# A change to a kernel

A Trainium2 kernel in Tile for eight cores. Each change is traced through the code before it is run; then its result is given, and at the end why.

## The inputs

From the reference program:

~~~python
D_MODEL = 1024
BATCH = 1
SEQ = 512
DEPTH = 2
HEAD_DIM = 64
N_MIX_HEADS = D_MODEL // HEAD_DIM
A_Q_HEADS = N_MIX_HEADS // 2
A_KV_HEADS = 2
B_Q_HEADS = N_MIX_HEADS - A_Q_HEADS
B_KV_HEADS = 2
MIX_WIDTH = (A_Q_HEADS + B_Q_HEADS) * HEAD_DIM
QA_W = A_Q_HEADS * HEAD_DIM
KVA_W = A_KV_HEADS * HEAD_DIM
QB_W = B_Q_HEADS * HEAD_DIM
KVB_W = B_KV_HEADS * HEAD_DIM
IN_WIDTH = QA_W + 2 * KVA_W + QB_W + 2 * KVB_W
SPLITS = [QA_W, QA_W + KVA_W, QA_W + 2 * KVA_W, QA_W + 2 * KVA_W + QB_W,
          QA_W + 2 * KVA_W + QB_W + KVB_W]
BLOCK = 128
WINDOW = 128
GRID_W = 64
ROPE_THETA = 10000.0
ROPE_FREQS = HEAD_DIM // 4
PEER_HEADS = 8
PEER_NKEYS = 128
PEER_EXPERTS = PEER_NKEYS * PEER_NKEYS
PEER_DKEY = 256
PEER_TOPK = 16
PEER_CHUNK = 128
DEEPNORM_ALPHA = (2.0 * DEPTH) ** 0.25
DEEPNORM_BETA = (8.0 * DEPTH) ** -0.25
LN_EPS = 1e-5
RMS_EPS = 1e-6
NEG_INF = -1e30
kernel_name = 'hymba_axial_window_peer_encoder'
_drawn_inputs = setup_float32
def setup_float32(seed: int = 0) -> dict:
    key = jax.random.key(0)
    ks = jax.random.split(key, 24)
    L, D = DEPTH, D_MODEL
    beta = DEEPNORM_BETA
    def nrm(k, shape, std):
        return jax.random.normal(k, shape, jnp.float32) * std
    x = nrm(ks[0], (BATCH, SEQ, D), 1.0)
    ln_in_g = 1.0 + nrm(ks[1], (D,), 0.02)
    ln_in_b = nrm(ks[2], (D,), 0.02)
    col_scale = jnp.concatenate([
        jnp.ones((QA_W + KVA_W,), jnp.float32), jnp.full((KVA_W,), beta, jnp.float32),
        jnp.ones((QB_W + KVB_W,), jnp.float32), jnp.full((KVB_W,), beta, jnp.float32)])
    w_in = nrm(ks[3], (L, D, IN_WIDTH), D ** -0.5) * col_scale
    qn_g = 1.0 + nrm(ks[4], (L, HEAD_DIM), 0.02)
    kn_g = 1.0 + nrm(ks[5], (L, HEAD_DIM), 0.02)
    sink = nrm(ks[6], (L, B_Q_HEADS), 0.5)
    gn_a_g = 1.0 + nrm(ks[7], (L, QA_W), 0.02)
    gn_b_g = 1.0 + nrm(ks[8], (L, QB_W), 0.02)
    w_o = nrm(ks[9], (L, MIX_WIDTH, D), beta * MIX_WIDTH ** -0.5)
    ln1_g = 1.0 + nrm(ks[10], (L, D), 0.02)
    ln1_b = nrm(ks[11], (L, D), 0.02)
    peer_wq = nrm(ks[12], (L, D, PEER_HEADS * PEER_DKEY), D ** -0.5)
    peer_keys = nrm(ks[13], (L, PEER_HEADS, 2, PEER_NKEYS, PEER_DKEY // 2), (PEER_DKEY // 2) ** -0.5)
    peer_u = nrm(ks[14], (L, PEER_EXPERTS, D), D ** -0.5)
    peer_v = nrm(ks[15], (L, PEER_EXPERTS, D), beta * (PEER_HEADS * PEER_TOPK) ** -0.5)
    ln2_g = 1.0 + nrm(ks[16], (L, D), 0.02)
    ln2_b = nrm(ks[17], (L, D), 0.02)
    return {'x': x, 'ln_in_g': ln_in_g, 'ln_in_b': ln_in_b, 'w_in': w_in,
            'qn_g': qn_g, 'kn_g': kn_g, 'sink': sink, 'gn_a_g': gn_a_g, 'gn_b_g': gn_b_g,
            'w_o': w_o, 'ln1_g': ln1_g, 'ln1_b': ln1_b, 'peer_wq': peer_wq,
            'peer_keys': peer_keys, 'peer_u': peer_u, 'peer_v': peer_v,
            'ln2_g': ln2_g, 'ln2_b': ln2_b}
def setup_float32(seed=0):
    import zlib
    import numpy as np
    out = dict(_drawn_inputs(seed))
    spreads = {}
    factors = {'qn_g': 8.0,
     'kn_g': 8.0,
     'sink': 8.0,
     'gn_a_g': 6.721,
     'gn_b_g': 8.0,
     'peer_wq': 2.685,
     'peer_keys': 2.678,
     'peer_u': 2.948,
     'peer_v': 2.681}
    for name, (base, spread) in spreads.items():
        noise = np.random.default_rng([zlib.crc32(name.encode()), seed]).standard_normal(out[name].shape)
        drawn = base * np.exp(spread * noise) if base else spread * noise
        out[name] = __import__('jax').numpy.asarray(drawn.astype(out[name].dtype))
    for name, factor in factors.items():
        out[name] = (out[name] * factor).astype(out[name].dtype)
    return out
def setup_inputs():
    return {k: jnp.asarray(v).astype(jnp.bfloat16) for k, v in setup_float32(0).items()}
~~~

## The kernel

This version passes the check below. Parts that the changes do not touch are left out, as marked.

~~~python
import numpy as np
import ml_dtypes
import concourse.bass as bass
import concourse.tile as tile
from concourse import mybir
ALL = ("core_a", "core_b", "hbm")
F32 = mybir.dt.float32
BF = mybir.dt.bfloat16
FH = mybir.dt.float16
I32 = mybir.dt.int32
ALU = mybir.AluOpType
AF = mybir.ActivationFunctionType
AX = mybir.AxisListType
# ... lines 14 to 17 left out
NCAND = [16, 8, 5, 4, 3, 2, 2, 2, 1, 1, 1, 1, 1, 1, 1, 1]
OFF = [sum(NCAND[:i]) for i in range(16)]
NC = sum(NCAND)
# ... lines 21 to 24 left out
        "peer_v": (None, ALL, None),
    }
def _tables():
    bf = ml_dtypes.bfloat16
    t = {}
    t["ident"] = np.eye(128).astype(bf)
    t["ones"] = np.full((128, 128), 1.0 / 1024.0, np.float32)
    blk = np.zeros((128, 128), np.float32)
    blk[:64, :64] = 1.0 / 64
    blk[64:, 64:] = 1.0 / 64
    t["blk"] = blk.astype(bf)
    rot = np.zeros((128, 128), np.float32)
    for base in range(0, 128, 32):
        for f in range(16):
# ... lines 39 to 46 stand in the diff
        for j in range(NCAND[i]):
            code[OFF[i] + j] = 16 * i + j
    t["code"] = np.tile(code, (128, 4))
    inv = (10000.0 ** (-np.arange(16, dtype=np.float64) / 16)).astype(np.float32)
    tok = np.arange(512)
    pos = np.stack([tok // 64, tok % 64], -1).astype(np.float32)
    cs = np.zeros((8, 128, 2, 64), np.float32)
    for p in range(128):
        d = p % 64
        ang = (pos[:, d // 32] * inv[d % 16]).astype(np.float32)
        cs[:, p, 0, :] = np.cos(ang).reshape(8, 64)
        cs[:, p, 1, :] = np.sin(ang).reshape(8, 64)
    t["cs"] = cs
    dist = np.abs(tok[:, None] - tok[None, :]).astype(np.float32)
    D = np.where(dist <= 128, -dist, np.float32(-1e30)).reshape(8, 64, 512)
    t["dist"] = np.concatenate([D, D], 1).astype(bf)
    sl = np.zeros((128, 4, 2, 64), np.float32)
    for g in range(4):
        for h2 in range(2):
            kv, c = g // 2, g % 2
            h = kv * 4 + 2 * c + h2
# ... lines 68 to 73 stand in the diff
    V, S, P, T, Y = nc.vector, nc.scalar, nc.gpsimd, nc.tensor, nc.sync
    out = outs[0]
    tabs = _tables()
    dr = {}
    for k, a in tabs.items():
        dr[k] = nc.inline_tensor(a, name="ktab_" + k)
    pid = nc.sync.partition_id()
    from contextlib import ExitStack
    with ExitStack() as es:
# ... lines 83 to 162 stand in the diff
            for kv in range(2):
                for ab in range(2):
                    r0 = ab * 512 + kv * 256
                    Y.dma_start(out=w[64 * kv:64 * kv + 64, 4 * ab:4 * ab + 4, :],
                                in_=ins["w_o"][l, r0:r0 + 256].rearrange("(i d) n -> d i n", d=64))
            W["wo"] = w
        def load_wq(l):
            w = wp.tile([128, 8, 2048], BF, tag="wq", name="wq")
            for h in range(4):
# ... lines 172 to 195 stand in the diff
            for m in range(8):
                ut = wp.tile([128, 2, 8, 128], BF, tag=f"ut{m}", name="ut")
# ... lines 198 to 204 stand in the diff
                        S.copy(out=dst, in_=src)
                    else:
                        V.tensor_copy(out=dst, in_=src)
                W["uT"].append(ut)
        def load_v(l):
            W["v"] = []
            for m in range(8):
                v = wp.tile([128, 2, 1024], BF, tag=f"v{m}", name="v")
# ... lines 213 to 222 stand in the diff
            V.tensor_tensor(out=m2[:], in0=mean[:], in1=mean[:], op=ALU.mult)
            var = sb.tile([128, 64], F32, tag="var", name="var")
            V.tensor_tensor(out=var[:], in0=mv[:, 64:128], in1=m2[:], op=ALU.subtract)
# ... lines 226 to 245 stand in the diff
        def rms_rope(src, n, gcol, dst, nm):
# ... lines 247 to 260 stand in the diff
            t1 = sb.tile([128, n * 64], F32, tag="t1" + nm, name="t1")
            P.tensor_tensor(out=v3(t1[:]), in0=v3(qn[:]), in1=cosb, op=ALU.mult)
            t2 = sb.tile([128, n * 64], F32, tag="rr" + nm, name="t2")
            V.tensor_tensor(out=v3(t2[:]), in0=v3(rp[:, 0:n * 64]), in1=sinb, op=ALU.mult)
            V.tensor_tensor(out=dst[0], in0=t1[:], in1=t2[:], op=ALU.add)
            if len(dst) == 2:
                V.tensor_tensor(out=t2[:], in0=t2[:], in1=dst[0], op=ALU.subtract)
                V.tensor_tensor(out=dst[1], in0=t2[:], in1=t1[:], op=ALU.add)
        def attention(l, hb, hl):
            win, g = W["win"], G[l]
            hs = [hb] if hl is None else [hb, hl]
            nh = 8 * len(hs)
            hk = [(h[:, k, :], k) for h in hs for k in range(8)]
            def mtile(dst, lo):
# ... lines 275 to 278 left out
                for kv in range(2):
                    c0 = lo[1] + 256 * kv + 64 * lo[2]
                    for n, (h, k) in enumerate(hk):
                        T.matmul(dst[64 * kv:64 * kv + 64], lhsT=win[:, k, c0:c0 + 64], rhs=h, start=(n == 0), stop=(n == nh - 1))
            pk = ps(name="pk")
            mtile(pk[:, 0:64], ("kv", 512))
            mtile(pk[:, 64:128], ("kv", 1280))
            pv = ps(name="pv")
            for ab, lo in ((0, 640), (1, 1408)):
                for n, (h, k) in enumerate(hk):
                    T.matmul(pv[0:64, 128 * ab:128 * ab + 128], lhsT=h, rhs=win[:, k, lo:lo + 128], start=(n == 0), stop=(n == nh - 1))
            prec = 1 if hl is None else 2
            nk = 1 + prec
            kT = sb.tile([128, nk, 64], FH, tag="kT", name="kT")
            vs = sb.tile([64, 256], FH, tag="vs", name="vs")
# ... lines 294 to 301 stand in the diff
                cc.wait_inc(cc.sems[0], i1, acquire=[kall[:]])
                cc.wait_inc(cc.sems[1], i2, acquire=[vall[:]])
            pqa, pqb = ps(name="pqa"), ps(name="pqb")
            for i in range(4):
# ... lines 306 to 360 stand in the diff
        def out_proj(oT, hf):
            pm = ps(name="pm")
            for dt in range(8):
                for k in range(8):
                    T.matmul(pm[:, 64 * dt:64 * dt + 64], lhsT=W["wo"][:, k, 128 * dt:128 * dt + 128], rhs=oT[:, k, :], start=(k == 0), stop=(k == 7))
            st = new_stat()
            V.scalar_tensor_tensor(out=st[:, :, 0, :], in0=hf[:], scalar=ALPHA, in1=pm[:].rearrange("p (k t) -> p k t", k=8), op0=ALU.mult, op1=ALU.add)
            return st
        def routing(hb):
            wq, keysT = W["wq"], W["keysT"]
            qp = sb.tile([128, 16, 64], FH, tag="qp", name="qp")
            for half in range(2):
                pq = ps(name="pq")
                for j in range(8):
                    hp = 8 * half + j
                    for k in range(8):
                        T.matmul(pq[:, 64 * j:64 * j + 64], lhsT=wq[:, k, 128 * hp:128 * hp + 128], rhs=hb[:, k, :], start=(k == 0), stop=(k == 7))
                S.copy(out=qp[:, 8 * half:8 * half + 8, :], in_=pq[:].rearrange("p (j t) -> p j t", j=8))
            sx = sb.tile([128, 8, 128], F32, tag="sx", name="sx")
            tt = sb.tile([128, 8, 16], F32, tag="tt", name="tt")
            for half in range(2):
                pscore = ps(name="pscore")
                for gg in range(2):
                    gq = 2 * half + gg
                    for h2 in range(2):
                        for p_ in range(2):
                            hp = (2 * gq + h2) * 2 + p_
# ... lines 388 to 394 stand in the diff
                    V.max(out=tt[:, a, 8:16], in_=sx[:, a, :])
            ni = sb.tile([128, 8, 16], I32, tag="ni", name="ni")
            V.tensor_scalar(out=ni[:], in0=tt[:].bitcast(I32), scalar1=127, scalar2=None, op0=ALU.bitwise_and)
            nf = sb.tile([128, 4, 2, 16], FH, tag="nf", name="nf")
            P.tensor_copy(out=nf[:].rearrange("p g a k -> p (g a) k"), in_=ni[:])
            t4 = tt[:].rearrange("p (g a) k -> p g a k", a=2)
            cand = sb.tile([128, 4, NC], F32, tag="cand", name="cand")
            for i, j, n in ((0, 1, 16), (1, 2, 8), (2, 3, 5), (3, 4, 4), (4, 5, 3), (5, 8, 2), (8, 16, 1)):
                m = j - i
                V.tensor_tensor(out=cand[:, :, OFF[i]:OFF[i] + m * n].rearrange("p g (m n) -> p g m n", m=m),
# ... lines 405 to 411 stand in the diff
            for gq in range(4):
                V.max(out=top[:, gq, 0:8], in_=cx[:, gq, :])
                V.match_replace(out=cy[:, gq, :], in_to_replace=top[:, gq, 0:8], in_values=cx[:, gq, :], imm_value=-3.0e38)
                V.max(out=top[:, gq, 8:16], in_=cy[:, gq, :])
            ci = sb.tile([128, 2, 4, 16], I32, tag="ci", name="ci")
            V.tensor_scalar(out=ci[:, 0], in0=top[:].bitcast(I32), scalar1=240, scalar2=4, op0=ALU.bitwise_and, op1=ALU.logical_shift_right)
            V.tensor_scalar(out=ci[:, 1], in0=top[:].bitcast(I32), scalar1=15, scalar2=None, op0=ALU.bitwise_and)
            cf = sb.tile([128, 2, 64], FH, tag="cf", name="cf")
            V.tensor_copy(out=cf[:], in_=ci[:].rearrange("p a g k -> p a (g k)"))
# ... lines 421 to 461 stand in the diff
                for pc in range(4):
                    cc.wait_inc(cc.sems[pc], incs[pc], acquire=[gb_[:, 1, pc].rearrange("p r i t -> p r (i t)")])
            return gb_
        def gather_h(hb):
            hall = sb.tile([128, 8, 8, 64], FH, tag="hall", name="hall")
            with tc.collective(replica_groups=GROUPS, shared_outs=[hall[:]], sems=1) as cc:
                inc = cc.remote_dma_broadcast_einops(hall[:].rearrange("p r k t -> p r (k t)"), hb[:].rearrange("p k t -> p (k t)"),
                                                     remote_sem=cc.sems[0], repeat="R p f -> S p R f")
                cc.wait_inc(cc.sems[0], inc, acquire=[hall[:]])
            return hall
        def u_stage(hall):
            acts = wp.tile([128, 16, 512], FH, tag="wo", name="acts")
            for i in range(16):
                pa = ps(name="pa")
# ... lines 476 to 479 left out
        def v_stage(acts, gbuf):
# ... lines 481 to 485 left out
            for pc in range(2):
                fs = wp.tile([128, 8, 4, 64], FH, tag=f"ut{pc}", name="fs")
                for dq in range(4):
# ... lines 489 to 492 left out
                    cpy = V.tensor_copy if dq % 2 else S.copy
                    cpy(out=fs[:, :, dq, :], in_=pf[:].rearrange("p (s t) -> p s t", s=8))
                f = wp.tile([128, 8, 4, 64], FH, tag=f"ut{2 + pc}", name="fr")
                with tc.collective(replica_groups=GROUPS, shared_outs=[f[:]], sems=1) as cc:
                    inc = cc.remote_dma_broadcast_einops(f[:].rearrange("p r k t -> p r (k t)"), fs[:].rearrange("p s k t -> p s (k t)"),
                                                         remote_sem=cc.sems[0], rearrange="R p S f -> S p R f")
                    cc.wait_inc(cc.sems[0], inc, acquire=[f[:]])
                fr.append(f)
            return fr
        def combine(fr, hf):
            st = new_stat()
            for pc in range(2):
                pf = ps(name="pfs")
                for r in range(8):
                    T.matmul(pf[:, 0:256], lhsT=ident_h[:], rhs=fr[pc][:, r].rearrange("p k t -> p (k t)"), start=(r == 0), stop=(r == 7))
# ... lines 508 to 516 stand in the diff
        st = new_stat()
# ... lines 518 to 545 stand in the diff
        with tc.collective(replica_groups=GROUPS, shared_outs=[za[:]], sems=1) as cc:
            inc = cc.remote_dma_broadcast_einops(za[:], zs[:], remote_sem=cc.sems[0], repeat="R p f -> S p R f")
            cc.wait_inc(cc.sems[0], inc, acquire=[za[:]])
        Y.dma_start(out=out[0].rearrange("(r t) d -> t r d", t=64), in_=za[:])
~~~

## The check

Each version is built for the chip and then run in the instruction-level simulator with its race detector on. The run must end, and the outputs must be finite and agree with the reference within bounds. A version can fail by a data race, a semaphore race, a deadlock, NaN or inf, wrong values, a read of memory that it has not written, or a refusal by the build. The simulator fills memory that was never written with NaN and refuses most reads of bytes that still belong to an earlier tile. Tile gives a tile its slot at its first write; tiles of one tag take their slots in the order in which the code first writes them, while other ready work may be reordered; a deadlock over slots is found when the kernel is built.

## Change 1, to the kernel above

~~~diff
--- before.py
+++ after.py
@@ -39,8 +39,8 @@
             rot[base + 16 + f, base + f] = -1.0
             rot[base + f, base + 16 + f] = 1.0
     t["rot"] = rot
-    t["iota"] = np.tile(np.arange(128, dtype=np.float32), (128, 1)).astype(bf)
-    t["iota16"] = np.tile(np.arange(16, dtype=np.float32), (128, 1)).astype(bf)
+    t["iorep"] = np.tile(np.repeat(np.arange(128), 8), (128, 1)).astype(np.float16)
+    t["rkrep"] = np.tile(np.repeat(np.arange(16), 64), (128, 1)).astype(np.float16)
     t["idx"] = np.tile(np.arange(128, dtype=np.int32), (128, 1))
     code = np.zeros((NC,), np.int32)
     for i in range(16):
@@ -68,6 +68,12 @@
             for r in range(2):
                 sl[64 * r + np.arange(64), g, h2, np.arange(64)] = 2.0 ** (-(h + 1.0))
     t["slope"] = sl.reshape(128, 512).astype(bf)
+    sel = np.zeros((128, 128), np.float32)
+    sel[0, :64] = 1
+    sel[1, 64:] = 1
+    t["pk16"] = np.concatenate([t.pop("ident"), t.pop("blk"), sel.astype(bf), t.pop("slope")], 1)
+    t["pk32"] = np.concatenate([t.pop("ones"), t.pop("rot"), t.pop("idx").view(np.float32), t.pop("code").view(np.float32)], 1)
+    t["pkh"] = np.concatenate([t.pop("iorep"), t.pop("rkrep")], 1)
     return t
 def kernel(tc, ins, outs):
     nc = tc.nc
@@ -83,80 +89,88 @@
         cp = es.enter_context(tc.sbuf_pool(name="const", bufs=1))
         wp = es.enter_context(tc.sbuf_pool(name="w", bufs=1))
         sb = es.enter_context(tc.sbuf_pool(name="sb", bufs=1))
+        ov = es.enter_context(tc.sbuf_pool(name="ov", bufs=1))
         pp = es.enter_context(tc.psum_pool(name="ps", bufs=1))
-        def ps(dt=F32, n=512, tag="ps", bufs=6, name="ps"):
+        def ps(dt=F32, n=512, tag="ps", bufs=4, name="ps"):
             return pp.tile([128, n], dt, tag=tag, bufs=bufs, name=name)
         xs = sb.tile([64, 1024], BF, tag="xz", name="xs")
         Y.dma_start(out=xs[:], in_=ins["x"][0])
-        def ctab(k, shape, dt):
-            tl = cp.tile(shape, dt, name="c_" + k)
-            Y.dma_start(out=tl[:], in_=dr[k][:])
-            return tl
+        pk16 = cp.tile([128, 896], BF, name="pk16")
+        Y.dma_start(out=pk16[:], in_=dr["pk16"][:])
+        ident, blk, selm, slope = pk16[:, 0:128], pk16[:, 128:256], pk16[:, 256:384], pk16[:, 384:896]
+        pk32 = cp.tile([128, 384 + 4 * NC], F32, name="pk32")
+        S.dma_start(out=pk32[:], in_=dr["pk32"][:])
+        ones, rot = pk32[:, 0:128], pk32[:, 128:256]
+        idxt, codet = pk32[:, 256:384].bitcast(I32), pk32[:, 384:384 + 4 * NC].bitcast(I32)
         eps_ln = cp.tile([128, 1], F32, name="eps_ln")
         V.memset(eps_ln[:], LN_EPS)
         eps_rms = cp.tile([128, 1], F32, name="eps_rms")
         V.memset(eps_rms[:], RMS_EPS)
+        def act_exp():
+            S.preload_act_table_set("natural_log_exp_and_others")
         def rsqrt(dst, src, eps):
             S.activation(out=dst, in_=src, func=AF.Ln, bias=eps[:])
             S.activation(out=dst, in_=dst, func=AF.Exp, scale=-0.5)
-        ident = ctab("ident", [128, 128], BF)
-        ident_h = cp.tile([128, 128], FH, name="ident_h")
-        P.tensor_copy(out=ident_h[:], in_=ident[:])
-        ones = ctab("ones", [128, 128], F32)
-        def gb(nm, src):
-            tl = cp.tile([128, 8], BF, name="g_" + nm)
-            Y.dma_start(out=tl[:], in_=src.rearrange("(k p) -> p k", p=128), allow_slow_non_contiguous=True)
-            return tl
-        gin = gb("lig", ins["ln_in_g"])
-        bin_ = gb("lib", ins["ln_in_b"])
+        act_exp()
+        rows = cp.tile([128, 128], BF, name="rows")
+        P.memset(rows[:], 0.0)
+        COL = {}
+        r0 = 0
+        for k in ("ln_in_g", "ln_in_b"):
+            S.dma_start(out=rows[r0:r0 + 8, :], in_=ins[k].rearrange("(k p) -> k p", p=128))
+            COL[k] = r0
+            r0 += 8
+        for k in ("ln1_g", "ln1_b", "ln2_g", "ln2_b"):
+            S.dma_start(out=rows[r0:r0 + 16, :], in_=ins[k].rearrange("l (k p) -> (l k) p", p=128))
+            COL[k] = r0
+            r0 += 16
+        for l in range(2):
+            for ab, k in enumerate(("gn_a_g", "gn_b_g")):
+                S.dma_start(out=rows[r0:r0 + 4, :].rearrange("i (v d) -> i v d", v=2), in_=ins[k][l].rearrange("(v i d) -> i v d", v=2, i=4))
+                COL[k, l] = r0
+                r0 += 4
+        for k in ("qn_g", "kn_g"):
+            for hh in range(2):
+                S.dma_start(out=rows[r0:r0 + 2, 64 * hh:64 * hh + 64], in_=ins[k][:, :])
+            COL[k] = r0
+            r0 += 2
+        sks = cp.tile([2, 2, 4], BF, name="sks")
+        S.dma_start(out=sks[:], in_=ins["sink"].rearrange("l (g h) -> h l g", h=2), allow_slow_non_contiguous=True)
         W = {}
         def load_win(l):
             w = wp.tile([128, 8, 1536], BF, tag="win", name="win")
-            for h in range(2):
-                Y.dma_start(out=w[:, 4 * h:4 * h + 4, :], in_=ins["w_in"][l, 512 * h:512 * h + 512].rearrange("(k p) n -> p k n", p=128))
+            for h in range(4):
+                Y.dma_start(out=w[:, 2 * h:2 * h + 2, :], in_=ins["w_in"][l, 256 * h:256 * h + 256].rearrange("(k p) n -> p k n", p=128))
             W["win"] = w
         load_win(0)
-        blk = ctab("blk", [128, 128], BF)
-        blkf = cp.tile([128, 128], F32, name="blkf")
-        P.tensor_copy(out=blkf[:], in_=blk[:])
-        rot = ctab("rot", [128, 128], F32)
         cs = cp.tile([128, 2, 64], F32, name="c_cs")
         Y.dma_start(out=cs[:], in_=dr["cs"][bass.ds(pid, 1)].rearrange("o p a t -> (o p) a t"))
-        slope = ctab("slope", [128, 512], BF)
         dist = cp.tile([128, 512], BF, name="c_dist")
         Y.dma_start(out=dist[:], in_=dr["dist"][bass.ds(pid, 1)].rearrange("o p s -> (o p) s"))
-        iota = ctab("iota", [128, 128], BF)
-        iota16 = ctab("iota16", [128, 16], BF)
-        idxt = ctab("idx", [128, 128], I32)
-        codet = ctab("code", [128, 4 * NC], I32)
+        pkh = cp.tile([128, 2048], FH, name="pkh")
+        iorep, rkrep = pkh[:, 0:1024].rearrange("p (n t) -> p n t", t=8), pkh[:, 1024:2048].rearrange("p (i k) -> p i k", i=16)
+        ident_h = cp.tile([128, 128], FH, name="ident_h")
+        P.tensor_copy(out=ident_h[:], in_=ident)
+        blkf = cp.tile([128, 128], F32, name="blkf")
+        P.tensor_copy(out=blkf[:], in_=blk)
+        prow = ps(BF, 1024, tag="tp", bufs=1, name="prow")
+        T.transpose(prow[:, 0:128], rows[:], ident)
+        cols = cp.tile([128, 128], F32, name="cols")
+        V.tensor_copy(out=cols[:], in_=prow[:, 0:128])
+        psk = ps(name="psk")
+        T.matmul(psk[:, 0:8], lhsT=selm[0:2, :], rhs=sks[:].rearrange("h l g -> h (l g)"), start=True, stop=True)
+        skc = cp.tile([128, 8], F32, name="skc")
+        V.tensor_copy(out=skc[:], in_=psk[:, 0:8])
+        gin, bin_ = cols[:, COL["ln_in_g"]:COL["ln_in_g"] + 8], cols[:, COL["ln_in_b"]:COL["ln_in_b"] + 8]
         G = []
+        qng = cp.tile([128, 2], F32, name="qng")
+        V.tensor_scalar(out=qng[:], in0=cols[:, COL["qn_g"]:COL["qn_g"] + 2], scalar1=0.125, scalar2=None, op0=ALU.mult)
         for l in range(2):
-            d = {}
-            for k in ("qn_g", "kn_g"):
-                tl = cp.tile([128, 1], BF, name=f"{k}{l}")
-                for hh in range(2):
-                    Y.dma_start(out=tl[64 * hh:64 * hh + 64], in_=ins[k][l].rearrange("(d o) -> d o", o=1), allow_slow_non_contiguous=True)
-                f = cp.tile([128, 1], F32, name=f"{k}f{l}")
-                if k == "qn_g":
-                    P.tensor_scalar(out=f[:], in0=tl[:], scalar1=0.125, scalar2=None, op0=ALU.mult)
-                else:
-                    P.tensor_copy(out=f[:], in_=tl[:])
-                d[k] = f
-            gn = cp.tile([128, 8], BF, name=f"gn{l}")
-            for ab, k in enumerate(("gn_a_g", "gn_b_g")):
-                for kv in range(2):
-                    Y.dma_start(out=gn[64 * kv:64 * kv + 64, 4 * ab:4 * ab + 4],
-                                in_=ins[k][l, 256 * kv:256 * kv + 256].rearrange("(i d) -> d i", d=64), allow_slow_non_contiguous=True)
-            d["gn"] = gn
-            sk = cp.tile([128, 4], BF, name=f"sk{l}")
-            for h2 in range(2):
-                Y.dma_start(out=sk[64 * h2:64 * h2 + 64, :],
-                            in_=ins["sink"][l].rearrange("(g h) -> h g", h=2)[h2:h2 + 1, :].broadcast_to((64, 4)), allow_slow_non_contiguous=True)
-            skf = cp.tile([128, 4], F32, name=f"skf{l}")
-            P.tensor_copy(out=skf[:], in_=sk[:])
-            d["sink"] = skf
+            d = {"qn_g": qng[:, l:l + 1], "kn_g": cols[:, COL["kn_g"] + l:COL["kn_g"] + l + 1]}
+            d["gn"] = cols[:, COL["gn_a_g", l]:COL["gn_a_g", l] + 8]
+            d["sink"] = skc[:, 4 * l:4 * l + 4]
             for k in ("ln1_g", "ln1_b", "ln2_g", "ln2_b"):
-                d[k] = gb(f"{k}{l}", ins[k][l])
+                d[k] = cols[:, COL[k] + 8 * l:COL[k] + 8 * l + 8]
             G.append(d)
         def load_wo(l):
             w = wp.tile([128, 8, 1024], BF, tag="wo", name="wo")
@@ -172,24 +186,23 @@
                 Y.dma_start(out=w[:, 2 * h:2 * h + 2, :], in_=ins["peer_wq"][l, 256 * h:256 * h + 256].rearrange("(k p) n -> p k n", p=128))
             W["wq"] = w
         def load_keys(l):
-            W["keys"] = []
+            kn = wp.tile([128, 16, 128], BF, tag="v7", name="keys")
             for half in range(2):
-                kn = wp.tile([128, 8, 128], BF, tag="un", bufs=3, name="keys")
-                Y.dma_start(out=kn[:], in_=ins["peer_keys"][l, 4 * half:4 * half + 4].rearrange("h p n d -> n (h p) d"))
-                W["keys"].append(kn)
+                Y.dma_start(out=kn[:, 8 * half:8 * half + 8, :], in_=ins["peer_keys"][l, 4 * half:4 * half + 4].rearrange("h p n d -> n (h p) d"))
+            W["keys"] = kn
         def prep_keys():
             kT = wp.tile([128, 16, 128], BF, tag="keysT", name="keysT")
             for half in range(2):
                 pt = ps(BF, 1024, tag="tp", bufs=1, name="tp")
                 for j in range(8):
-                    T.transpose(pt[:, 128 * j:128 * j + 128], W["keys"][half][:, j, :], ident[:])
+                    T.transpose(pt[:, 128 * j:128 * j + 128], W["keys"][:, 8 * half + j, :], ident)
                 S.copy(out=kT[:, 8 * half:8 * half + 8, :], in_=pt[:].rearrange("p (j n) -> p j n", j=8))
             W["keysT"] = kT
         def load_u(l):
             W["u"] = []
-            for i in range(16):
-                un = wp.tile([128, 1024], BF, tag="un", bufs=3, name="un")
-                Y.dma_start(out=un[:], in_=ins["peer_u"][l, 128 * i:128 * i + 128, :])
+            for m in range(8):
+                un = wp.tile([128, 2, 1024], BF, tag=f"v{m}", name="un")
+                Y.dma_start(out=un[:], in_=ins["peer_u"][l, 256 * m:256 * m + 256, :].rearrange("(i p) d -> p i d", p=128))
                 W["u"].append(un)
         def prep_u():
             W["uT"] = []
@@ -198,7 +211,7 @@
                 for e2 in range(2):
                     pt = ps(BF, 1024, tag="tp", bufs=1, name="tp")
                     for k in range(8):
-                        T.transpose(pt[:, 128 * k:128 * k + 128], W["u"][2 * m + e2][:, 128 * k:128 * k + 128], ident[:])
+                        T.transpose(pt[:, 128 * k:128 * k + 128], W["u"][m][:, e2, 128 * k:128 * k + 128], ident)
                     dst = ut[:, e2]
                     src = pt[:].rearrange("p (k e) -> p k e", k=8)
                     if e2 == 0:
@@ -213,10 +226,12 @@
                 Y.dma_start(out=v[:], in_=ins["peer_v"][l, 256 * m:256 * m + 256, :].rearrange("(i p) d -> p i d", p=128))
                 W["v"].append(v)
         def layer_norm(st, g, b, final=False, lo=False):
-            S.activation(out=st[:, :, 1, :], in_=st[:, :, 0, :], func=AF.Square)
-            mv = ps(name="mv")
+            act_exp()
+            for h in range(2):
+                S.activation(out=st[:, 4 * h:4 * h + 4, 1, :], in_=st[:, 4 * h:4 * h + 4, 0, :], func=AF.Square)
+            mv = ps(name="mv", tag="pb", bufs=2)
             for k in range(8):
-                T.matmul(mv[:, 0:128], lhsT=ones[:], rhs=st[:, k], start=(k == 0), stop=(k == 7))
+                T.matmul(mv[:, 0:128], lhsT=ones, rhs=st[:, k], start=(k == 0), stop=(k == 7))
             mean = sb.tile([128, 64], F32, tag="mean", name="mean")
             V.tensor_copy(out=mean[:], in_=mv[:, 0:64])
             m2 = sb.tile([128, 64], F32, tag="m2", name="m2")
@@ -226,20 +241,22 @@
             rstd = sb.tile([128, 64], F32, tag="rstd", name="rstd")
             rsqrt(rstd[:], var[:], eps_ln)
             z = st[:, :, 1, :]
+            hb = sb.tile([128, 8, 64], BF if final else FH, tag="hb", bufs=2, name="hb")
+            hf = None if final else sb.tile([128, 8, 64], F32, tag="hf", name="hf")
+            hl = sb.tile([128, 8, 64], FH, tag="hl", name="hl") if lo else None
             V.tensor_tensor(out=z, in0=st[:, :, 0, :], in1=mean[:].unsqueeze(1).broadcast_to((128, 8, 64)), op=ALU.subtract)
-            V.tensor_tensor(out=z, in0=z, in1=rstd[:].unsqueeze(1).broadcast_to((128, 8, 64)), op=ALU.mult)
-            V.tensor_tensor(out=z, in0=z, in1=g[:].unsqueeze(2).broadcast_to((128, 8, 64)), op=ALU.mult)
-            bb = b[:].unsqueeze(2).broadcast_to((128, 8, 64))
-            hb = sb.tile([128, 8, 64], BF if final else FH, tag="hb", bufs=2, name="hb")
-            V.tensor_tensor(out=hb[:], in0=z, in1=bb, op=ALU.add)
-            if final:
-                return None, hb, None
-            hf = sb.tile([128, 8, 64], F32, tag="hf", name="hf")
-            P.tensor_tensor(out=hf[:], in0=z, in1=bb, op=ALU.add)
-            hl = None
-            if lo:
-                hl = sb.tile([128, 8, 64], FH, tag="hl", name="hl")
-                V.tensor_tensor(out=hl[:], in0=hf[:], in1=hb[:], op=ALU.subtract)
+            for E, k0, k1 in ((V, 0, 5), (P, 5, 8)):
+                n = k1 - k0
+                zz = st[:, k0:k1, 1, :]
+                bb = b[:, k0:k1].unsqueeze(2).broadcast_to((128, n, 64))
+                E.tensor_tensor(out=zz, in0=zz, in1=rstd[:].unsqueeze(1).broadcast_to((128, n, 64)), op=ALU.mult)
+                E.tensor_tensor(out=zz, in0=zz, in1=g[:, k0:k1].unsqueeze(2).broadcast_to((128, n, 64)), op=ALU.mult)
+                E.tensor_tensor(out=hb[:, k0:k1], in0=zz, in1=bb, op=ALU.add)
+                if not final:
+                    P.tensor_tensor(out=hf[:, k0:k1], in0=zz, in1=bb, op=ALU.add)
+                if lo:
+                    V.tensor_tensor(out=zz, in0=zz, in1=hb[:, k0:k1], op=ALU.subtract)
+                    V.tensor_tensor(out=hl[:, k0:k1], in0=zz, in1=bb, op=ALU.add)
             return hf, hb, hl
         def new_stat():
             return sb.tile([128, 8, 2, 64], F32, tag="st", name="st")
@@ -247,14 +264,14 @@
             exact = len(dst) == 2
             sq = sb.tile([128, n * 64], F32 if exact else BF, tag="sq" + nm if n == 1 else "eq", name="sq")
             S.activation(out=sq[:], in_=src, func=AF.Square)
-            ss = ps(name="ss")
-            T.matmul(ss[:, 0:n * 64], lhsT=blkf[:] if exact else blk[:], rhs=sq[:], start=True, stop=True)
+            ss = ps(name="ss", tag="pb", bufs=2)
+            T.matmul(ss[:, 0:n * 64], lhsT=blkf[:] if exact else blk, rhs=sq[:], start=True, stop=True)
             r = sb.tile([128, n * 64], F32, tag="rr" + nm, name="rr")
             rsqrt(r[:], ss[:, 0:n * 64], eps_rms)
             qn = sb.tile([128, n * 64], F32, tag="qn" + nm, name="qn")
-            V.scalar_tensor_tensor(out=qn[:], in0=src, scalar=gcol[:], in1=r[:], op0=ALU.mult, op1=ALU.mult)
-            rp = ps(name="rp")
-            T.matmul(rp[:, 0:n * 64], lhsT=rot[:], rhs=qn[:], start=True, stop=True)
+            V.scalar_tensor_tensor(out=qn[:], in0=src, scalar=gcol, in1=r[:], op0=ALU.mult, op1=ALU.mult)
+            rp = ps(name="rp", tag="pb", bufs=2)
+            T.matmul(rp[:, 0:n * 64], lhsT=rot, rhs=qn[:], start=True, stop=True)
             v3 = lambda a: a.rearrange("p (n t) -> p n t", n=n)
             cosb = cs[:, 0, :].unsqueeze(1).broadcast_to((128, n, 64))
             sinb = cs[:, 1, :].unsqueeze(1).broadcast_to((128, n, 64))
@@ -294,8 +311,8 @@
             rms_rope(pk[:, 0:64], 1, g["kn_g"], [kT[:, 1 + i] for i in range(prec)], "k")
             S.copy(out=kT[:, 0], in_=pk[:, 64:128])
             S.copy(out=vs[:], in_=pv[0:64, 0:256])
-            kall = sb.tile([128, 8, nk, 64], FH, tag="kall", name="kall")
-            vall = sb.tile([128, 4, 256], FH, tag="vall", name="vall")
+            kall = ov.tile([128, 8, nk, 64], FH, tag="kall", name="kall", offset=0)
+            vall = ov.tile([128, 4, 256], FH, tag="vall", name="vall", offset=3072)
             with tc.collective(replica_groups=GROUPS, shared_outs=[kall[:], vall[:]], sems=2) as cc:
                 i1 = cc.remote_dma_broadcast_einops(kall[:].rearrange("p r a t -> p r (a t)"), kT[:].rearrange("p a t -> p (a t)"), remote_sem=cc.sems[0], repeat="R p f -> S p R f")
                 i2 = cc.remote_dma_broadcast_einops(vall[:], vs[:], remote_sem=cc.sems[1], repeat="R (j i) c -> S (R i) j c", sizes={"j": 4, "i": 16})
@@ -306,55 +323,72 @@
                 mtile(pqa[:, 64 * i:64 * i + 64], ("q", 0, i))
             for i in range(4):
                 mtile(pqb[:, 64 * i:64 * i + 64], ("q", 768, i))
-            qT = sb.tile([128, nk, 256], FH, tag="qT", name="qT")
+            qT = ov.tile([128, nk, 256], FH, tag="qT", name="qT", offset=10240)
             rms_rope(pqa[:, 0:256], 4, g["qn_g"], [qT[:, 1 + i, :] for i in range(prec)], "q")
             S.activation(out=qT[:, 0, :], in_=pqb[:, 0:256], func=AF.Copy, scale=0.125)
             po = ps(name="po", tag="po", bufs=1)
-            for ab in (1, 0):
-                for kv in range(2):
-                    for c in range(2):
-                        gi = kv * 2 + c
-                        pr = slice(64 * kv, 64 * kv + 64)
-                        sc = ps(name="sc")
-                        prods = [(0, 0)] if ab else [(1, 1), (1, 2), (2, 1)] if prec == 2 else [(1, 1)]
-                        for n, (qi, ki) in enumerate(prods):
-                            T.matmul(sc[:], lhsT=qT[pr, qi, 128 * c:128 * c + 128], rhs=kall[pr, :, ki, :], start=(n == 0), stop=(ab == 0 and n == len(prods) - 1))
-                        if ab:
-                            T.matmul(sc[:], lhsT=slope[pr, 128 * gi:128 * gi + 128], rhs=dist[pr, :], start=False, stop=True)
-                        m = sb.tile([128, 1], F32, tag="m", bufs=4, name="m")
-                        V.tensor_reduce(out=m[:], in_=sc[:], axis=AX.X, op=ALU.max, negate=True)
-                        den = sb.tile([128, 1], F32, tag="den", bufs=4, name="den")
-                        if ab:
-                            m2 = sb.tile([128, 1], F32, tag="mm2", bufs=4, name="mm2")
-                            V.scalar_tensor_tensor(out=m2[:], in0=g["sink"][:, gi:gi + 1], scalar=-1.0, in1=m[:], op0=ALU.mult, op1=ALU.min)
-                            m = m2
-                            es_ = sb.tile([128, 1], F32, tag="es", bufs=4, name="es")
-                            S.activation(out=es_[:], in_=g["sink"][:, gi:gi + 1], func=AF.Exp, bias=m[:])
-                        p = sb.tile([128, 4, 8, 16], FH, tag="p", bufs=3, name="p")
-                        S.activation(out=p[:].rearrange("q j r i -> q r j i"), in_=sc[:].rearrange("q (r j i) -> q r j i", r=8, j=4),
-                                     func=AF.Exp, bias=m[:], accum_out=den[:])
-                        if ab:
-                            V.tensor_tensor(out=den[:], in0=den[:], in1=es_[:], op=ALU.add)
-                        rd = sb.tile([128, 1], F32, tag="rd", bufs=4, name="rd")
-                        V.reciprocal(out=rd[:], in_=den[:])
-                        dg = sb.tile([128, 128], FH, tag="dg", bufs=2, name="dg")
-                        V.tensor_scalar(out=dg[:], in0=ident_h[:], scalar1=rd[:], scalar2=None, op0=ALU.mult)
-                        pt = ps(name="pt")
-                        for j in range(4):
-                            T.matmul(pt[:, 128 * j:128 * j + 128], lhsT=p[:, j].rearrange("q r i -> q (r i)"), rhs=dg[:], start=True, stop=True)
-                        pT = sb.tile([128, 4, 128], FH, tag="pT", bufs=2, name="pT")
-                        cpy = V.tensor_copy if gi % 2 else S.copy
-                        cpy(out=pT[:], in_=pt[:].rearrange("s (j q) -> s j q", j=4))
-                        for j in range(4):
-                            T.matmul(po[pr, 256 * ab + 128 * c:256 * ab + 128 * c + 128],
-                                     lhsT=vall[:, j, 128 * ab + 64 * kv:128 * ab + 64 * kv + 64], rhs=pT[:, j, :], start=(j == 0), stop=(j == 3))
+            grp = [(ab, kv, c) for ab in (0, 1) for kv in range(2) for c in range(2)]
+            scs, pts = {}, {}
+            def scores(ab, kv, c):
+                gi = kv * 2 + c
+                pr = slice(64 * kv, 64 * kv + 64)
+                sc = ps(name="sc")
+                prods = [(0, 0)] if ab == 0 else [(1, 1), (1, 2), (2, 1)] if prec == 2 else [(1, 1)]
+                for n, (qi, ki) in enumerate(prods):
+                    T.matmul(sc[:], lhsT=qT[pr, qi, 128 * c:128 * c + 128], rhs=kall[pr, :, ki, :], start=(n == 0), stop=(ab == 1 and n == len(prods) - 1))
+                if ab == 0:
+                    T.matmul(sc[:], lhsT=slope[pr, 128 * gi:128 * gi + 128], rhs=dist[pr, :], start=False, stop=True)
+                scs[ab, gi] = sc
+            def soft(ab, kv, c):
+                gi = kv * 2 + c
+                sc = scs[ab, gi]
+                m = sb.tile([128, 1], F32, tag="m", bufs=4, name="m")
+                V.tensor_reduce(out=m[:], in_=sc[:], axis=AX.X, op=ALU.max, negate=True)
+                den = sb.tile([128, 1], F32, tag="den", bufs=4, name="den")
+                if ab == 0:
+                    m2 = sb.tile([128, 1], F32, tag="mm2", bufs=4, name="mm2")
+                    V.scalar_tensor_tensor(out=m2[:], in0=g["sink"][:, gi:gi + 1], scalar=-1.0, in1=m[:], op0=ALU.mult, op1=ALU.min)
+                    m = m2
+                    es_ = sb.tile([128, 1], F32, tag="es", bufs=4, name="es")
+                    S.activation(out=es_[:], in_=g["sink"][:, gi:gi + 1], func=AF.Exp, bias=m[:])
+                p = ov.tile([128, 4, 8, 16], FH, tag="p", bufs=3, name="p", offset=5120)
+                S.activation(out=p[:].rearrange("q j r i -> q r j i"), in_=sc[:].rearrange("q (r j i) -> q r j i", r=8, j=4),
+                             func=AF.Exp, bias=m[:], accum_out=den[:])
+                if ab == 0:
+                    V.tensor_tensor(out=den[:], in0=den[:], in1=es_[:], op=ALU.add)
+                rd = sb.tile([128, 1], F32, tag="rd", bufs=4, name="rd")
+                V.reciprocal(out=rd[:], in_=den[:])
+                dg = sb.tile([128, 128], FH, tag="dg", bufs=2, name="dg")
+                V.tensor_scalar(out=dg[:], in0=ident_h[:], scalar1=rd[:], scalar2=None, op0=ALU.mult)
+                pts[ab, gi] = (p, dg)
+            def values(ab, kv, c):
+                gi = kv * 2 + c
+                pr = slice(64 * kv, 64 * kv + 64)
+                p, dg = pts[ab, gi]
+                pt = ps(name="pt", tag="pb", bufs=2)
+                for j in range(4):
+                    T.matmul(pt[:, 128 * j:128 * j + 128], lhsT=p[:, j].rearrange("q r i -> q (r i)"), rhs=dg[:], start=True, stop=True)
+                pT = ov.tile([128, 4, 128], FH, tag="pT", bufs=2, name="pT", offset=8192)
+                cpy = V.tensor_copy if gi % 2 else S.copy
+                cpy(out=pT[:], in_=pt[:].rearrange("s (j q) -> s j q", j=4))
+                for j in range(4):
+                    T.matmul(po[pr, 256 * (1 - ab) + 128 * c:256 * (1 - ab) + 128 * c + 128],
+                             lhsT=vall[:, j, 128 * (1 - ab) + 64 * kv:128 * (1 - ab) + 64 * kv + 64], rhs=pT[:, j, :], start=(j == 0), stop=(j == 3))
+            with tc.manual_schedule(engines={mybir.EngineType.PE}):
+                for n in range(len(grp) + 3):
+                    if n < len(grp):
+                        scores(*grp[n])
+                    if n >= 3:
+                        values(*grp[n - 3])
+                    if n < len(grp):
+                        soft(*grp[n])
             osq = sb.tile([128, 512], BF if hl is None else F32, tag="eq", name="osq")
             S.activation(out=osq[:], in_=po[:], func=AF.Square)
-            ss = ps(name="oss")
-            T.matmul(ss[:], lhsT=blk[:] if hl is None else blkf[:], rhs=osq[:], start=True, stop=True)
+            ss = ps(name="oss", tag="pb", bufs=2)
+            T.matmul(ss[:], lhsT=blk if hl is None else blkf[:], rhs=osq[:], start=True, stop=True)
             rs = sb.tile([128, 8, 64], F32, tag="sx", name="ors")
             rsqrt(rs[:].rearrange("p i q -> p (i q)"), ss[:], eps_rms)
-            V.tensor_tensor(out=rs[:], in0=rs[:], in1=g["gn"][:].unsqueeze(2).broadcast_to((128, 8, 64)), op=ALU.mult)
+            V.tensor_tensor(out=rs[:], in0=rs[:], in1=g["gn"].unsqueeze(2).broadcast_to((128, 8, 64)), op=ALU.mult)
             oT = sb.tile([128, 8, 64], FH, tag="oT", name="oT")
             V.tensor_tensor(out=oT[:], in0=po[:].rearrange("p (i q) -> p i q", i=8), in1=rs[:], op=ALU.mult)
             return oT
@@ -388,7 +422,7 @@
                             c0 = 256 * gg + 128 * p_
                             T.matmul(pscore[64 * h2:64 * h2 + 64, c0:c0 + 128], lhsT=qp[:, hp, :], rhs=keysT[:, hp, :], start=True, stop=True)
                 V.scalar_tensor_tensor(out=sx[:, 4 * half:4 * half + 4, :].bitcast(I32), in0=pscore[:].bitcast(I32).rearrange("p (a n) -> p a n", a=4),
-                                       scalar=-128, in1=idxt[:].unsqueeze(1).broadcast_to((128, 4, 128)), op0=ALU.bitwise_and, op1=ALU.bitwise_or)
+                                       scalar=-128, in1=idxt.unsqueeze(1).broadcast_to((128, 4, 128)), op0=ALU.bitwise_and, op1=ALU.bitwise_or)
                 for a in range(4 * half, 4 * half + 4):
                     V.max(out=tt[:, a, 0:8], in_=sx[:, a, :])
                     V.match_replace(out=sx[:, a, :], in_to_replace=tt[:, a, 0:8], in_values=sx[:, a, :], imm_value=-3.0e38)
@@ -405,7 +439,7 @@
                                 in0=t4[:, :, 1, 0:n].unsqueeze(2).broadcast_to((128, 4, m, n)),
                                 in1=t4[:, :, 0, i:j].unsqueeze(3).broadcast_to((128, 4, m, n)), op=ALU.add)
             cx = sb.tile([128, 4, NC], F32, tag="cx", name="cx")
-            V.scalar_tensor_tensor(out=cx[:].rearrange("p g c -> p (g c)").bitcast(I32), in0=cand[:].rearrange("p g c -> p (g c)").bitcast(I32), scalar=-256, in1=codet[:],
+            V.scalar_tensor_tensor(out=cx[:].rearrange("p g c -> p (g c)").bitcast(I32), in0=cand[:].rearrange("p g c -> p (g c)").bitcast(I32), scalar=-256, in1=codet,
                                    op0=ALU.bitwise_and, op1=ALU.bitwise_or)
             cy = sb.tile([128, 4, NC], F32, tag="cy", name="cy")
             top = sb.tile([128, 4, 16], F32, tag="top", name="top")
@@ -421,41 +455,47 @@
             res = sb.tile([128, 3, 64], FH, tag="res", name="res")
             ex = sb.tile([128, 4, 16], F32, tag="ex", name="ex")
             P.tensor_tensor(out=ex[:], in0=top[:], in1=top[:, :, 0:1].broadcast_to((128, 4, 16)), op=ALU.subtract)
+            act_exp()
             S.activation(out=ex[:], in_=ex[:], func=AF.Exp)
             dn = sb.tile([128, 4], F32, tag="dn", name="dn")
             V.tensor_reduce(out=dn[:], in_=ex[:], axis=AX.X, op=ALU.add)
             V.reciprocal(out=dn[:], in_=dn[:])
             P.tensor_tensor(out=res[:, 2, :].rearrange("p (g k) -> p g k", g=4), in0=ex[:], in1=dn[:].unsqueeze(2).broadcast_to((128, 4, 16)), op=ALU.mult)
+            eq = sb.tile([128, 2, 16, 64], FH, tag="sx", name="eq")
             for a in range(2):
-                eq = sb.tile([128, 64, 16], FH, tag="eq", name="eq")
-                V.tensor_tensor(out=eq[:], in0=cf[:, a, :].unsqueeze(2).broadcast_to((128, 64, 16)),
-                                in1=iota16[:].unsqueeze(1).broadcast_to((128, 64, 16)), op=ALU.is_equal)
-                e4 = eq[:].rearrange("p (g k) i -> p g k i", g=4)
-                V.tensor_tensor(out=e4, in0=e4, in1=nf[:, :, a, :].unsqueeze(2).broadcast_to((128, 4, 16, 16)), op=ALU.mult)
-                with nc.allow_low_precision("one nonzero integer below 128 per sum"):
-                    V.tensor_reduce(out=res[:, a, :], in_=eq[:], axis=AX.X, op=ALU.add)
-            ptr = ps(FH, 1024, name="ptr")
+                V.tensor_tensor(out=eq[:, a], in0=rkrep, in1=cf[:, a, :].unsqueeze(1).broadcast_to((128, 16, 64)), op=ALU.is_equal)
+                e4 = eq[:, a].rearrange("p i (g k) -> p i g k", g=4)
+                V.tensor_tensor(out=e4, in0=e4, in1=nf[:, :, a, :].rearrange("p g i -> p i g").unsqueeze(3).broadcast_to((128, 16, 4, 16)), op=ALU.mult)
+            for n in (8, 4, 2):
+                V.tensor_tensor(out=eq[:, :, 0:n], in0=eq[:, :, 0:n], in1=eq[:, :, n:2 * n], op=ALU.add)
+            V.tensor_tensor(out=res[:, 0:2, :], in0=eq[:, :, 0], in1=eq[:, :, 1], op=ALU.add)
+            ptr = ps(FH, 1024, name="ptr", tag="pb", bufs=2)
             for a in range(3):
                 for h2 in range(2):
                     pr = slice(64 * h2, 64 * h2 + 64)
                     T.transpose(ptr[pr, 64 * a:64 * a + 64], res[pr, a, :], ident_h[pr, pr])
-            rT = sb.tile([128, 3, 64], F32, tag="rT", name="rT")
+            rT = sb.tile([128, 3, 64], FH, tag="rT", name="rT")
             V.tensor_copy(out=rT[:], in_=ptr[:, 0:192].rearrange("p (a t) -> p a t", a=3))
             gb_ = wp.tile([128, 2, 4, 8, 16, 16], FH, tag="wq", name="gbuf")
             with tc.collective(replica_groups=GROUPS, shared_outs=[gb_[:, 1]], sems=4) as cc:
                 incs = []
                 for pc in range(4):
-                    for q4 in range(4):
-                        pg = ps(name="pg")
-                        for tq in range(4):
-                            t_ = pc * 16 + q4 * 4 + tq
-                            o1 = sb.tile([128, 128], FH, tag="o1", bufs=4, name="o1")
-                            o2 = sb.tile([128, 128], FH, tag="o2", bufs=4, name="o2")
-                            V.tensor_scalar(out=o1[:], in0=iota[:], scalar1=rT[:, 0, t_:t_ + 1], scalar2=None, op0=ALU.is_equal)
-                            V.tensor_scalar(out=o2[:], in0=iota[:], scalar1=rT[:, 1, t_:t_ + 1], scalar2=rT[:, 2, t_:t_ + 1], op0=ALU.is_equal, op1=ALU.mult)
-                            T.matmul(pg[:, 128 * tq:128 * tq + 128], lhsT=o2[:], rhs=o1[:], start=True, stop=True)
-                        S.copy(out=gb_[:, 0, pc].rearrange("p s i t -> p (s i) t")[:, :, 4 * q4:4 * q4 + 4],
-                               in_=pg[:].rearrange("p (t i) -> p i t", t=4))
+                    for q8 in range(2):
+                        t0 = pc * 16 + q8 * 8
+                        E = P if pc == 3 else V
+                        o1 = ov.tile([128, 128, 8], FH, tag="o1", bufs=3, name="o1", offset=0)
+                        o2 = ov.tile([128, 128, 8], FH, tag="o2", bufs=3, name="o2", offset=6144)
+                        rb = lambda a: rT[:, a, t0:t0 + 8].unsqueeze(1).broadcast_to((128, 128, 8))
+                        E.tensor_tensor(out=o1[:], in0=iorep, in1=rb(0), op=ALU.is_equal)
+                        E.tensor_tensor(out=o2[:], in0=iorep, in1=rb(1), op=ALU.is_equal)
+                        E.tensor_tensor(out=o2[:], in0=o2[:], in1=rb(2), op=ALU.mult)
+                        for q4 in range(2):
+                            pg = ps(name="pg", tag="pb", bufs=2)
+                            for tq in range(4):
+                                T.matmul(pg[:, 128 * tq:128 * tq + 128], lhsT=o2[:, :, 4 * q4 + tq], rhs=o1[:, :, 4 * q4 + tq], start=True, stop=True)
+                            c0 = 8 * q8 + 4 * q4
+                            S.copy(out=gb_[:, 0, pc].rearrange("p s i t -> p (s i) t")[:, :, c0:c0 + 4],
+                                   in_=pg[:].rearrange("p (t i) -> p i t", t=4))
                     incs.append(cc.remote_dma_broadcast_einops(
                         gb_[:, 1, pc].rearrange("p r i t -> p r (i t)"), gb_[:, 0, pc].rearrange("p s i t -> p s (i t)"),
                         remote_sem=cc.sems[pc], rearrange="R p S f -> S p R f"))
@@ -508,9 +548,8 @@
                 V.scalar_tensor_tensor(out=st[:, 4 * pc:4 * pc + 4, 0, :], in0=hf[:, 4 * pc:4 * pc + 4, :], scalar=ALPHA,
                                        in1=pf[:, 0:256].rearrange("p (k t) -> p k t", k=4), op0=ALU.mult, op1=ALU.add)
             return st
+        load_keys(0)
         load_wo(0)
-        load_keys(0)
-        load_wq(0)
         px = ps(BF, 1024, name="px")
         for k in range(8):
             T.transpose(px[:, 64 * k:64 * k + 64], xs[:, 128 * k:128 * k + 128], ident[0:64, 0:64])
@@ -518,28 +557,31 @@
         V.tensor_copy(out=st[:, :, 0, :], in_=px[:, 0:512].rearrange("p (k t) -> p k t", k=8))
         hf, hb, hl = layer_norm(st, gin, bin_, lo=True)
         for l in range(2):
+            oT = attention(l, hb, hl)
+            prep_keys()
             load_u(l)
-            oT = attention(l, hb, hl)
+            if l == 0:
+                load_wq(0)
+                Y.dma_start(out=pkh[:], in_=dr["pkh"][:])
             st = out_proj(oT, hf)
             hf, hb, hl = layer_norm(st, G[l]["ln1_g"], G[l]["ln1_b"])
-            prep_keys()
             prep_u()
             load_v(l)
+            if l == 0:
+                load_win(1)
             hall = gather_h(hb)
             gbuf = routing(hb)
             acts = u_stage(hall)
-            if l == 0:
-                load_win(1)
             fr = v_stage(acts, gbuf)
             if l == 0:
+                load_wq(1)
                 load_keys(1)
-                load_wq(1)
                 load_wo(1)
             st = combine(fr, hf)
             hf, hb, hl = layer_norm(st, G[l]["ln2_g"], G[l]["ln2_b"], final=(l == 1))
         pz = ps(BF, 1024, name="pz")
         for k in range(8):
-            T.transpose(pz[0:64, 128 * k:128 * k + 128], hb[:, k, :], ident[:])
+            T.transpose(pz[0:64, 128 * k:128 * k + 128], hb[:, k, :], ident)
         zs = sb.tile([64, 1024], BF, tag="xz", name="zs")
         V.tensor_copy(out=zs[:], in_=pz[0:64, :])
         za = wp.tile([64, 8, 1024], BF, tag="win", name="za")
~~~

### Trace

1. Inventory, in diff order.
   - Tables: `iota` and `iota16` become fp16 `iorep` and `rkrep`. The small tables are packed into `pk16`, `pk32` and `pkh`, with a new `sel`.
   - Pools: a new pool `ov`; `ps` drops from 6 to 4 buffers.
   - Constants: gains go through `rows`, one transpose and `cols`; sinks go through `sks` and a matmul.
   - Loads: `win` in four pieces; keys in tag `v7`; `un` in tags `v0` to `v7`.
   - `layer_norm`: split between V and P; `hl` computed from `zz`.
   - `rms_rope`, `oss`, `mv`, `ptr`, `pg`, `pt`: new PSUM tag `pb` with 2 buffers.
   - Attention: three-stage pipeline under `manual_schedule` for PE, with `ov` tiles at offsets.
   - Routing: `eq` laid out by rank in tag `sx`, tree sum, fp16 `rT`, one-hots for eight tokens at a time, P used for `pc == 3`.
   - Main program: loads and `prep_keys` moved.

2. Packed tables. `pk16` is 128+128+128+512 = 896 columns, as the tile says. With NC = 16+8+5+4+3+6+8 = 50, `pk32` has 384+200 columns. The slices 0:128 `ones`, 128:256 `rot`, 256:384 `idx`, 384:584 `code` follow the concatenation order. The int tables are viewed as float32, so bits are kept, and they are read back by `.bitcast(I32)`. `pkh` is 1024+1024 fp16. Each popped name is absent from later `dr` uses in the printed lines.

3. Row indices in `rows`. `ln_in_g` 0, `ln_in_b` 8, then 16, 32, 48, 64 for the four layer gains (16 rows each), `gn` from 80 (layer 0: 80, 84; layer 1: 88, 92), `qn_g` 96, `kn_g` 98, end 100.
   - The 128x128 transpose also reads rows 100 to 127. Are they written? `P.memset(rows[:], 0.0)` writes them.
   - `gn`: row `r0+i`, column 64v+d holds element 256v+64i+d. After the transpose, partition 64v+d, column i holds it, which is the removed layout. `COL["gn_a_g", l]` plus 8 takes a then b for that layer.
   - `ln1_g` row 8l+k gives `COL[k] + 8*l`. `qng` carries the 0.125 factor.

4. Sinks. `sks[h, l, g]` is `sink[l, 2g+h]`. The matmul with `selm[0:2, :]` copies row 0 to partitions 0–63 and row 1 to 64–127. That equals the removed `sk` for each half. Values multiply by 1, so they are exact.

5. PSUM. `ps` 4, `tp` 1, `po` 1, `pb` 2 make 8 banks of 2 KiB, the count the Trainium skill gives. `ptr` is 1024 fp16, which is one bank.

6. SBUF, roughly. The `w` pool holds win 24576, wo 16384, wq 32768, keysT 4096, ut 32768, v 32768: 140 KiB. `ov` ends at 12288. Constants are near 11 KiB, and the `sb` tags come to about 30 KiB in the printed lines. The sum is near 193 KiB against about 208 usable, so it does not approach the limit.

7. Tag `v7` across time. keys(0) is written, `prep_keys` reads it, `load_u(0)` writes v0..v7, `prep_u` reads, `load_v` writes, `v_stage` reads, `load_keys(1)` writes. Each write in code order follows the last read of the previous holder. The same holds for `wq` (weights, `gbuf`, weights), for `wo` (weights, `acts`, weights) and for `win` (read by `attention(0)` before `load_win(1)`). `un` row index: tile m, `e2` holds 256m+128·e2+p, matching the earlier 2m+e2.

8. First reads of moved data. `keysT` is produced by `prep_keys` before `routing`. `load_wq(0)` and the `pkh` DMA come before `routing(0)`. `pkh` is viewed earlier, but viewing reads nothing.

9. Layer norm. For k 0..5 V and for k 5..8 P scale `zz`, write `hb`, then P writes `hf`; only after that does V overwrite `zz` with `zz - hb` for `hl`. Does the overwrite reach `hf` too early? The `hf` read is traced first, so Tile makes V wait. `hl` = (z−hb)+b is the same residual. All P operands are in SBUF.

10. Attention meaning. `ab` is inverted: `ab == 0` now takes the `(0, 0)` product, slope and sink, and writes `256 * (1 - ab)` = 256, where the old `ab == 1` wrote. The value columns `128 * (1 - ab)` agree. The window matmul closes the group with `stop=True` when `ab == 0`.

11. Attention slots. Trips: n=0 to 2 issue scores and soft; n=3 issues scores(3), values(0), soft(3); n=10 issues values(7).
    - `p` has 3 slots: soft(3) needs p0, read by values(0), which is earlier in code. That closes.
    - `dg` has 2 slots: soft(2) needs dg0, whose reader values(0) is traced later, at n=3. Is this a cycle? On PE, values(0) follows scores(3). scores(3) takes the fourth `ps` slot, freed by the projection tiles, and needs nothing from soft(2). values(0) needs p0, dg0 and a `pb` slot, none from soft(2). So V's dg(2) waits and PE advances.
    - Middle trip: dg(4) waits for values(2) at n=5 after scores(5). scores(5) reuses sc1, already read by soft(1). pt(2) reuses pt(0), copied by S for gi 0. values(1) on PE in between needs V's copy of pT(1); that copy is traced before soft(4) and does not need dg(4). It is ready while dg(4) is not.
    - Last: dg(7) waits for values(5) at n=8, where no scores are issued.
    - Only PE is held to program order by the manual block, so this costs time and makes no cycle.

12. `po` accumulation. The Trainium skill's PSUM page warns that a second `first_mm` in one bank and quadrant clears the bits of an open group. The four-matmul `j` loop completes each group before the next starts, and PE order is fixed. `sc` and `pt` use other banks.

13. `ov` overlap. Attention: kall 0–3072, vall to 5120, p 3×1024 to 8192, pT to 10240, qT 1536 to 11776. Routing: o1 3×2048 to 6144, o2 to 12288. The ranges within each phase are disjoint; across phases they alias.
    - Lifetimes: attention(l) tiles are finished before `hall`, `hb` and routing, since `oT` feeds them. In layer 1, kall receives remote writes over old o1 bytes. Could a faster peer write early? It would need this core's ready signal, given in `tc.collective(... shared_outs=[kall[:], vall[:]])`. Also a peer reaches layer 1 only after receiving this core's f pieces, which depend on gbuf pieces, hence on all o1 and o2 reads here. The data flow itself orders it. How `offset=` enters the dependency tracking is not printed, so a small risk stays.

14. Routing decode. `rkrep[i, k]` = i is compared with `cf`; `e4` multiplies by nf at (g, i) broadcast over k. The tree 8, 4, 2, then 0+1 sums sixteen ranks. One nonzero integer below 128 per sum is exact in fp16. `eq` in tag `sx` is 2·16·64·2 = 4096 bytes, the size of `sx`, whose last read is the final `V.max` into `tt`, earlier.

15. One-hots. `iorep[n, t]` = n; `rb(0)` gives eight tokens. First trip t0=0, middle pc=1,q8=1 t0=24, last t0=56. `c0` = 8·q8+4·q4 covers 0, 4, 8, 12. fp16 `rT` loses nothing, since `ptr` was fp16. The matmul takes step-8 operands, which stay within the partition. P handles pc 3 with SBUF operands only. The Trainium skill does not say whether GpSimd's `is_equal` takes fp16.

16. P ordering. The `wait_inc` calls for all pieces come after all four broadcasts in code. Each send depends on the `gb_` copies, which depend on o1 and o2; no line makes P's pc 3 work depend on a wait.

17. Weighing. No index, shape, bank or lifetime fault was found. The riskiest new access is the aliased `ov` area, closed by the data flow of step 13; next is `dg` with two slots, closed by the absence of a dependence from values(n−2) on soft(n). The forecast is that the version passes, with residual doubt about `offset=` and the P compare.

Verdict before the run: it passes the check (chance of passing: 79 in 100).

### Result

The version was refused by the build.

~~~text
AssertionError: tensor_tensor on nc.gpsimd: is_equal with in0 dt.float16, in1 dt.float16 and out dt.float16 has no Pool-engine datapath: with a floating-point out the Pool engine runs only pow, or add, subtract and mult on floating-point inputs (neuron-cc: NCC_IBIR766 "the Pool engine only supports pow/add/subtract/mult for float TensorTensor", or NCC_IXCG966 / NCC_IXCG083 when in0 is a 32- or 64-bit integer); use nc.vector.tensor_tensor
~~~

## Trying a fix

The message refuses a `tensor_tensor` on `nc.gpsimd`: `is_equal` with fp16 inputs and output. The new line `E = P if pc == 3 else V` sets it off. For `pc == 3` it sends the `is_equal` lines that write `o1` and `o2` to P, and `iorep`, `rT`, `o1` and `o2` are all fp16. By the message, with a floating-point output P runs only pow, or add, subtract and mult on floating-point inputs. Steps 15 and 17 only raised a doubt here. The repair, as the message suggests, puts both comparisons on V for every `pc`; the multiply into `o2` is allowed and stays on P. Undoing `E` would also remove that valid share. The other printed `tensor_tensor` calls on P, those through `E` in `layer_norm` included, are adds, subtracts and mults.

~~~diff
--- before.py
+++ after.py
@@ -487,6 +487,6 @@
                         o2 = ov.tile([128, 128, 8], FH, tag="o2", bufs=3, name="o2", offset=6144)
                         rb = lambda a: rT[:, a, t0:t0 + 8].unsqueeze(1).broadcast_to((128, 128, 8))
-                        E.tensor_tensor(out=o1[:], in0=iorep, in1=rb(0), op=ALU.is_equal)
-                        E.tensor_tensor(out=o2[:], in0=iorep, in1=rb(1), op=ALU.is_equal)
+                        V.tensor_tensor(out=o1[:], in0=iorep, in1=rb(0), op=ALU.is_equal)
+                        V.tensor_tensor(out=o2[:], in0=iorep, in1=rb(1), op=ALU.is_equal)
                         E.tensor_tensor(out=o2[:], in0=o2[:], in1=rb(2), op=ALU.mult)
                         for q4 in range(2):
~~~

V runs the same fp16 comparison for `pc` 0 to 2, so the refusal goes away. P keeps one fp16 mult on SBUF tiles, and Tile orders it after V's write of `o2` and before the matmuls. No slot or byte count changes. The refusal came while the kernel was being traced, so later stages are untested: the `offset=` tiles, two `dg` slots under `manual_schedule`, and the SBUF total may still hide a fault. The slot chains traced so far close, which favours a pass. Chance of passing: 77 in 100.

The patched version passed the check.

The run confirms that the two compares on P were the fault and that the rest builds and passes; the patched version was not run on a chip. The patch cures the fault for the check. It gives up P's compares for `pc == 3`, so V does all of them; P keeps the multiply there. No other printed line needs the same change.

## Why change 1 failed

The deciding rule is the build's own, as its message gives it: on the Pool engine, a `tensor_tensor` compare with a floating-point output is refused whatever the shapes or addresses. Before the change each removed one-hot was built by `V.tensor_scalar`, and the rank compare against `iota16` was a `V.tensor_tensor`, so no printed compare reached Pool.

On a chip. The build refuses this version, so no program exists and nothing reaches a chip.

The trace in hindsight. Step 15 reached the place and left open whether GpSimd's `is_equal` takes fp16. It checked only that Pool's operands are in SBUF, and step 17 carried the doubt as residual with 79 for a pass. The code gave grounds for more weight: every removed compare ran on V, and the other Pool `tensor_tensor` lines in the diff use mult, subtract or add. That contrast marks the compare as the riskiest new instruction, though the refusal itself rests on the build's rule.

Step 11 is right about `dg`: soft(2) waits for values(0), traced at n=3, and soft(4), traced at n=4, waits for values(2) at n=5. No cycle follows, and the patched version built and passed with that order. Step 6 puts the `sb` tags too low: the printed `sb` tiles, with `hall` at 8192 bytes, come to about 40 KiB and not 30. The total is near 203 KiB and does come close to the 208 usable, though it still fits. Step 16 called P safe from waits, but never asked whether its operation was allowed.

To carry over. When a change lets an engine variable send an elementwise instruction to GpSimd, check the operation together with the input and output dtypes for every value the variable takes. In a `tensor_tensor` with a floating-point output, a compare such as `is_equal` is refused there, while pow, and add, subtract and mult on floating-point inputs, are accepted.
